# A change to a kernel

A Trainium2 kernel in Tile. Each change is traced through the code before it is run; then its result is given, and at the end why.

## The inputs

From the reference program:

~~~python
D_MODEL = 1024
BATCH = 1
SEQ = 2048
DEPTH = 1
DEC_BATCH = 8
DEC_SEQ = 4
PAST_LEN = 16384
PAGE_SIZE = 128
D_MIX = D_MODEL
GLA_WIDTH = D_MIX // 2
GLA_HEADS = 4
GLA_DK = GLA_WIDTH // 2 // GLA_HEADS
GLA_DV = GLA_WIDTH // GLA_HEADS
GLA_RANK = 16
GLA_TAU = 16.0
GLA_CHUNK = 64
SGU_WIDTH = D_MIX - GLA_WIDTH
SGU_HEADS = 4
SGU_DH = SGU_WIDTH // SGU_HEADS
SGU_CHUNK = 128
N_MEM = 256
MEM_HEADS = 4
MEM_DH = D_MODEL // MEM_HEADS
D_FF = 2816
CONV_W = 3
EPS = 1e-6
QK_COLS = GLA_HEADS * GLA_DK
SPLIT_SIZES = (QK_COLS, QK_COLS, GLA_WIDTH, GLA_WIDTH, GLA_RANK, SGU_WIDTH, SGU_WIDTH)
D_IN = 2 * QK_COLS + 2 * GLA_WIDTH + GLA_RANK + 2 * SGU_WIDTH
kernel_name = "hymba_gla_sgu_mem_convffn_step"
_drawn_inputs = setup_inputs
def setup_inputs(seed: int = 0) -> dict:
    key = jax.random.key(seed)
    ks = iter(jax.random.split(key, 40))
    nrm = lambda shape, s=1.0: jax.random.normal(next(ks), shape, jnp.float32) * s
    L = DEPTH
    return {
        "x_prompt": nrm((BATCH, SEQ, D_MODEL)),
        "x_sample": nrm((DEC_BATCH, DEC_SEQ, D_MODEL)),
        "mem_prompt": nrm((BATCH, N_MEM, D_MODEL)),
        "state_gla": nrm((L, DEC_BATCH, GLA_HEADS, GLA_DK, GLA_DV), 0.5),
        "state_conv": nrm((L, DEC_BATCH, CONV_W - 1, D_FF)),
        "cache_mem_k": nrm((L, DEC_BATCH, N_MEM, MEM_HEADS, MEM_DH)),
        "cache_mem_v": nrm((L, DEC_BATCH, N_MEM, MEM_HEADS, MEM_DH)),
        "g_mix": 1.0 + nrm((L, D_MODEL), 0.02),
        "w_in": nrm((L, D_MODEL, D_IN), D_MODEL ** -0.5),
        "w_alpha": nrm((L, GLA_RANK, QK_COLS), GLA_RANK ** -0.5),
        "b_alpha": nrm((L, QK_COLS), 0.02),
        "g_gla_out": 1.0 + nrm((L, GLA_HEADS, GLA_DV), 0.02),
        "g_sgu": 1.0 + nrm((L, SGU_HEADS, SGU_DH), 0.02),
        "w_s": nrm((L, SGU_HEADS, SGU_CHUNK, SGU_CHUNK), 0.5 * SGU_CHUNK ** -0.5),
        "b_s": 1.0 + nrm((L, SGU_HEADS, SGU_CHUNK), 0.02),
        "w_out": nrm((L, D_MIX, D_MODEL), D_MIX ** -0.5),
        "g_x": 1.0 + nrm((L, D_MODEL), 0.02),
        "g_mem": 1.0 + nrm((L, D_MODEL), 0.02),
        "wq_x": nrm((L, D_MODEL, D_MODEL), D_MODEL ** -0.5),
        "wk_x": nrm((L, D_MODEL, D_MODEL), D_MODEL ** -0.5),
        "wv_x": nrm((L, D_MODEL, D_MODEL), D_MODEL ** -0.5),
        "wo_x": nrm((L, D_MODEL, D_MODEL), D_MODEL ** -0.5),
        "g_ffn": 1.0 + nrm((L, D_MODEL), 0.02),
        "w_gate": nrm((L, D_MODEL, D_FF), D_MODEL ** -0.5),
        "w_up": nrm((L, D_MODEL, D_FF), D_MODEL ** -0.5),
        "conv_w": nrm((L, CONV_W, D_FF), CONV_W ** -0.5),
        "conv_b": nrm((L, D_FF), 0.02),
        "w_down": nrm((L, D_FF, D_MODEL), D_FF ** -0.5),
        "g_final": 1.0 + nrm((D_MODEL,), 0.02),
    }
def setup_inputs(seed=0):
    import zlib
    import numpy as np
    out = dict(_drawn_inputs(seed))
    spreads = {}
    factors = {'b_alpha': 6.378,
     'g_gla_out': 6.49,
     'g_sgu': 8.709,
     'b_s': 6.72,
     'g_x': 8.0,
     'g_mem': 2.875,
     'g_ffn': 7.531,
     'conv_b': 17.265,
     'g_final': 20.514}
    for name, (base, spread) in spreads.items():
        noise = np.random.default_rng([zlib.crc32(name.encode()), seed]).standard_normal(out[name].shape)
        drawn = base * np.exp(spread * noise) if base else spread * noise
        out[name] = __import__('jax').numpy.asarray(drawn.astype(out[name].dtype))
    for name, factor in factors.items():
        out[name] = (out[name] * factor).astype(out[name].dtype)
    return out
~~~

## The kernel

This version passes the check below. Parts that the changes do not touch are left out, as marked.

~~~python
from contextlib import ExitStack
from types import SimpleNamespace as NS_
import concourse.bass as bass
import concourse.tile as tile
from concourse import mybir
from concourse.masks import make_identity
from concourse._compat import with_exitstack
F32 = mybir.dt.float32
F32R = mybir.dt.float32r
U8 = mybir.dt.uint8
AF = mybir.ActivationFunctionType
ALU = mybir.AluOpType
# ... lines 13 to 16 left out
D = 1024
KT = 8
DFF = 2816
FT = 22
SB = 512
NSB = 4
NS = 32
# ... lines 24 to 29 left out
Q0, K0, V0, R0, A0, U0, SV0 = 0, 256, 512, 1024, 1536, 1552, 2064
# ... lines 31 to 40 left out
):
# ... lines 42 to 60 left out
    def mps(name):
        return mmp.tile([128, 512], F32, tag="mm", name=name)
# ... lines 63 to 69 left out
    def split_scaled(hi, lo, src, g):
        out = act.activation(hi, src, AF.Copy, scale=g)
# ... lines 72 to 74 left out
    def behind(first, then):
        tc.add_manual_dep(then.ins, first.ins.name, in_turn, reason="in turn")
    def mm3(ps, wh, wl, xh, xl, first, last):
        out = pe.matmul(ps, wh, xh, start=first, stop=False)
        pe.matmul(ps, wh, xl, start=False, stop=False)
        pe.matmul(ps, wl, xh, start=False, stop=last)
# ... lines 81 to 83 left out
    def wload(w, k0, nk, m0, mw, name):
        raw = wraw(name)
        r3 = raw[:, :nk * mw].rearrange("p (k m) -> p k m", k=nk)
        nc.sync.dma_start(r3, w[k0 * 128:(k0 + nk) * 128, m0:m0 + mw].rearrange("(k p) m -> p k m", p=128))
# ... lines 88 to 149 left out
    def seven_tokens(a, b, H, name, apart=False):
# ... lines 151 to 153 left out
        one = U(f"w1{name}", F32R)
# ... lines 155 to 158 left out
        if apart:
# ... lines 160 to 163 left out
        for nm, src, first, second in (("b", b, "A12", "S4"), ("u", t24, "S2", "A22"), ("t", t13, "S1", "S3")):
            if nm == "t":
                h, l, c = th, tl, slice(H if apart else 0, 2 * H)
# ... lines 167 to 177 left out
    def seven_step(plain, sums, get_xs, H, use, name, early=False, then=None):
        seq = ("A11", "S1", "A12", "S2", "S3", "S4", "A22") if early else ("A11", "S2", "S1", "S3", "A12", "S4", "A22")
        joint = 2 * H <= 512 and not early
        units, at = [], {}
        for nm in seq:
# ... lines 183 to 186 left out
            elif nm not in at:
# ... lines 188 to 191 left out
        def fn(*ws):
# ... lines 193 to 195 left out
            xs = get_xs()
            last = len(xs) - 1
# ... lines 198 to 200 left out
            def prod(nm, k0, k1):
                if nm not in ps:
# ... lines 203 to 205 left out
                    else:
                        ps[nm] = (mps if early and len(ps) > 3 else acc)(f"a_{name}{nm}"), 0
                bank, i = ps[nm]
                for k in range(k0, k1):
                    mm3(bank[:, i * H:(i + 1) * H], half(nm, 0, k), half(nm, 1, k), *xs[k][nm], k == 0, k == last)
# ... lines 211 to 214 left out
            if early:
                for nm in seq:
                    prod(nm, 0, last)
            for nm in seq:
                prod(nm, last if early else 0, last + 1)
# ... lines 220 to 223 left out
                elif nm == "S2":
                    dve.tensor_tensor(q3, got(nm), q0, ALU.add)
                    if early:
                        c11()
                elif nm == "S3":
# ... lines 229 to 236 left out
                elif nm == "A12" and not early:
                    c11()
                elif nm == "S4" and not joint:
                    dve.tensor_tensor(q1, got(nm), q1, ALU.add)
                elif nm == "A22":
# ... lines 242 to 246 left out
        return Step(fn, units)
# ... lines 248 to 250 left out
    def flush(before=None):
# ... lines 252 to 260 left out
        ps = mps(f"bcp_{name}")
# ... lines 262 to 315 left out
    sum4 = const([128, NS], "sum4")
    dve.tensor_reduce(sum4, ident.rearrange("p (g t) -> p t g", g=4), AX.X, ALU.add)
# ... lines 318 to 324 left out
    def load_cols(name, *vectors):
        rows = U(f"rows{name}")
        at = {}
        r0 = 0
        for nm, src in vectors:
            n = src.shape[0]
            nc.sync.dma_start(rows[r0:r0 + n, :128], src)
            at[nm] = r0
            r0 += n
        ps = mps(f"colps{name}")
        pe.transpose(ps[:, :r0], rows[:r0, :128], ident[:r0, :r0])
# ... lines 336 to 382 left out
    def sample_conv():
# ... lines 384 to 393 left out
    class Step:
        def __init__(self, fn, units=()):
            self.fn, self.units = fn, list(units)
    def weave(main, *sides):
        out = []
        due = [0.0] * len(sides)
        at = [0] * len(sides)
        for i, m in enumerate(main):
            out.append(m)
            for j, (steps, first, last) in enumerate(sides):
                if i < first:
                    continue
                due[j] = len(steps) * min(1.0, (i - first + 1) / (last - first + 1))
                while at[j] < len(steps) and at[j] < due[j] - 1e-9:
                    out.append(steps[at[j]])
                    at[j] += 1
        for j, (steps, _, _) in enumerate(sides):
            out += steps[at[j]:]
        return out
    def run(steps):
        queue = [(i, u) for i, st in enumerate(steps) for u in st.units]
# ... lines 415 to 418 left out
        for i, st in enumerate(steps):
# ... lines 420 to 427 left out
            st.fn(*ready.pop(i, []))
# ... lines 429 to 450 left out
    def mem_norm():
        xt, ss = mem_st.xt, narrow("mss")
        mem_st.pair = []
        for k2 in range(4):
# ... lines 455 to 461 left out
            for kk in range(2):
                s = slice(kk * 256, (kk + 1) * 256)
                last = split_scaled(hi[:, s], lo[:, s], ps[:, s], gcol("gmem", 2 * k2 + kk))
                mem_st.pair.append((hi[:, s], lo[:, s]))
        for c in range(2):
            for j in range(2):
                behind(last, act.activation(junk, xt[c][j][:, :512], AF.Square,
# ... lines 469 to 472 left out
        ps = mps("mbc")
# ... lines 474 to 521 left out
    def fold_qk(h, j):
# ... lines 523 to 526 left out
        for kk in range(2):
# ... lines 528 to 537 left out
            m0, m1 = slice(0, 256), slice(256, 512)
# ... lines 539 to 549 left out
            dve.tensor_tensor(t13[:, m0], f[:, m0], f[:, m1], ALU.add)
            dve.tensor_tensor(t13[:, m1], e[:, m0], f[:, m0], ALU.subtract)
            dve.tensor_tensor(t24[:, m0], t13[:, m0], e[:, m0], ALU.subtract)
            dve.tensor_tensor(t24[:, m1], e[:, m1], t24[:, m0], ALU.subtract)
            for i, t in enumerate((t13, t24)):
                put(sums[:, 2 * i:2 * i + 2, jj], t[:, :512].rearrange("p (s m) -> p s m", s=2))
    def fold_vo(h, jh, wu):
# ... lines 557 to 559 left out
        wh, wl = wu
        flush()
        for mt in range(2):
            ps = mps(f"vop{h}{jh}{mt}")
            for dt in range(2):
                a = dt * 256 + mt * 128
                mm3(ps, vh[:, a:a + 128], vl[:, a:a + 128], wh[:, dt], wl[:, dt], dt == 0, dt == 1)
            hi, lo = U(f"voh{h}{jh}{mt}", F32R), U(f"vol{h}{jh}{mt}", F32R)
            split(hi[:, :512], lo[:, :512], ps)
            kk = 2 * h + mt
            for x, t in enumerate((hi, lo)):
                put(vod[kk // 4][:, 2 * jh:2 * jh + 2, x, kk % 4],
                    t[:, :512].bitcast(F32).rearrange("p (m c) -> p m c", m=2))
    mem_steps = []
    for nm, w, od in (("k", wk_x, o_mem_k), ("v", wv_x, o_mem_v)):
        od = od[0, 0].rearrange("m h d -> m (h d)")
        for h in range(4):
            mem_steps.append(Step(lambda a, b, nm=nm, h=h, od=od: mem_proj(nm, h, od, a, b),
                                  [(w[0], 4 * j, 4, h * 256, 256, f"w{nm}{h}{j}") for j in range(2)]))
    qk_steps = []
    for h, j in ((2 * i + hh, j) for i in range(2) for j in range(2) for hh in range(2)):
        qk_steps.append(Step(lambda a, h=h, j=j: turn_wq(h, j, a), [wraw_unit(wq_x[0], 4 * j, 4, h * 256, 256, f"wqf{h}{j}")]))
        qk_steps.append(Step(lambda h=h, j=j: fold_qk(h, j)))
    vo_steps = [Step(lambda a, h=h, jh=jh: fold_vo(h, jh, a), [(wo_x[0], 2 * h, 2, jh * 512, 512, f"wof{h}{jh}")])
                for h in range(4) for jh in range(2)]
    def chunks_of(sample):
        return [(0, 272), (272, 272)] if sample else [(0, 512)]
    def wmake(w, k0, nk, m0, mw, name, dst, u):
        def load():
            raw = wload(w, k0, nk, m0, mw, name)
            hi, lo = wsplit(raw, name)
            seven_make(raw, hi, lo, *dst, u, name)
            return hi, lo
        return load
    def fm_step(w, m0, get_xs, sample, evac, name, make=None):
        def fn(*ws):
            xs = get_xs()
            for mm in range(2):
                ms = slice(mm * 128, (mm + 1) * 128)
                for ci, (c0, cw) in enumerate(chunks_of(sample)):
                    ps = acc(f"a_{name}{mm}{ci}")
                    for k in range(8):
                        wh, wl = ws[k // 4]
                        mm3(ps[:, :cw], wh[:, k % 4, ms], wl[:, k % 4, ms], xs[k][0][:, c0:c0 + cw],
                            xs[k][1][:, c0:c0 + cw], k == 0, k == 7)
                    evac(mm, ps[:, :cw], c0, cw)
# ... lines 606 to 612 stand in the diff
            if j == 1:
                ps["q"] = mps(f"t_{name}q")
            for k, raw in reversed(held):
                pe.matmul(ps["q"][hr[k % 4]], sxg[:, k * NS:(k + 1) * NS], raw, start=j == 1, stop=j == 3)
            held.clear()
            if j == 3:
                ps["t"] = T_(f"t_{name}t")
                act.activation(ps["t"][:, :512], ps["q"], AF.Copy)
        def fn(j, wu):
            xs = get_xs()
            raw, wh, wl = wu
            if sample:
                held.extend((2 * j + kk, raw[:, kk]) for kk in range(2))
                if j % 2:
                    spread(j)
            for c in range(4):
                cs = slice(c * 128, (c + 1) * 128)
                if j == 0:
                    ps[c] = acc(f"t_{name}{c}")
                for kk in range(2):
                    k = 2 * j + kk
# ... lines 634 to 649 stand in the diff
        xr = x_sample.rearrange("b t d -> (b t) d")
        def load(c):
            src = x_prompt[0, s * SB + c * 128:s * SB + (c + 1) * 128, :] if c < 4 else xr
            n = 128 if c < 4 else NS
            row = []
            for j in range(2):
                t = (X if c < 4 else U)(f"x{s}_{c}{j}")
                nc.sync.dma_start(t[:n, :512], src[:, j * 512:(j + 1) * 512])
                act.activation(junk[:n], t[:n, :512], AF.Square, accum_out=B.xss[:n, 5 * j + c:5 * j + c + 1])
                row.append(t)
            B.xt[c] = row
        def first():
            B.xss, B.xrs, B.xt = narrow(f"xss{s}"), narrow(f"xrs{s}"), {}
            B.h = [U(f"h{s}_{k}") for k in range(8)]
            B.xs = []
            load(0)
            load(1)
            if sample:
                load(4)
        def trans(half, k2):
            ps = mps(f"xt{s}_{half}{k2}")
            for kk in range(2):
                k = 2 * k2 + kk
                for c in range(2):
                    pe.transpose(ps[:, kk * 256 + c * 128:kk * 256 + (c + 1) * 128],
                                 B.xt[2 * half + c][k // 4][:, (k % 4) * 128:(k % 4 + 1) * 128], ident)
            for kk in range(2):
                dst = B.h[2 * k2 + kk][:, half * 256:(half + 1) * 256]
                src = ps[:, kk * 256:(kk + 1) * 256]
                if kk:
                    act.activation(dst, src, AF.Copy)
                else:
                    dve.tensor_copy(dst, src)
        def second():
            load(2)
            load(3)
        def smp():
            sp = mps(f"xts{s}")
            for k in range(8):
                pe.transpose(sp[:, k * NS:(k + 1) * NS],
                             B.xt[4][k // 4][:NS, (k % 4) * 128:(k % 4 + 1) * 128], ident[:NS, :NS])
            for k in range(8):
                dve.tensor_copy(B.h[k][:, SB:TM], sp[:, k * NS:(k + 1) * NS])
        def rstd():
            dve.tensor_tensor(B.xss[:, 0:4], B.xss[:, 0:4], B.xss[:, 5:9], ALU.add)
# ... lines 695 to 700 left out
        def xn(k):
            hi, lo = U(f"xh{s}_{k}", F32R), U(f"xl{s}_{k}", F32R)
            split_scaled(hi[:, :T], lo[:, :T], B.h[k][:, :T], gcol("gmix", k))
            B.xs.append((hi, lo))
# ... lines 705 to 707 left out
        if sample:
            out.append(smp)
        out += [lambda k2=k2: trans(1, k2) for k2 in range(4)]
        out += [lambda k=k: xn(k) for k in range(8)] + [rstd, bcast]
        return [Step(f) for f in out]
    def carry_sample(B, prev):
        def fn():
            for k in range(8):
                pool.tensor_tensor(B.h[k][:, SB:TM], prev.h[k][:, SB:TM], smp.d[:, k * NS:(k + 1) * NS], ALU.add)
        return Step(fn)
    def proj_steps(B):
        s, sample = B.s, B.mix_sample
        T = TM if sample else SB
        nt = 5 if sample else 4
        w = w_in[0]
        xs = lambda: B.xs
        def ev_tm(key, f):
            def evac(ps, c, n):
                if c == 0:
                    B.__dict__[key] = [U(f"{key}{s}{c}") for c in range(nt)]
                f(B.__dict__[key][c][:n, :512], ps, B.xrs[:n, c:c + 1])
            return evac
        def ev_fm(key, i0, f):
            def evac(mm, ps, c0, cw):
                i = i0 + mm
                if c0 == 0:
                    B.__dict__.setdefault(key, {})[i] = U(f"{key}{s}{i}")
                f(B.__dict__[key][i][:, c0:c0 + cw], ps, B.xbc[:, c0:c0 + cw])
            return evac
        scaled = lambda o, i, f: dve.tensor_scalar(o, i, f, None, ALU.mult)
        times = lambda o, i, f: dve.tensor_tensor(o, i, f, ALU.mult)
        def gelu_times(o, i, f):
            dve.tensor_tensor(o, i, f, ALU.mult)
            act.activation(o, o, AF.Gelu_apprx_tanh)
        def a_fn():
            B.aT = T_(f"aT{s}")
            for ci, (c0, cw) in enumerate(chunks_of(sample)):
                ps = mps(f"ap{s}{ci}")
                for k in range(8):
                    pe.matmul(ps[hr[k % 4], :cw], wa[:, k], B.h[k][:, c0:c0 + cw], start=k < 4, stop=k >= 4)
                act.activation(B.aT[:, c0:c0 + cw], ps[:, :cw], AF.Copy)
        out = tm_steps(w, SV0, xs, sample, ev_tm("sv", lambda o, i, f: act.activation(o, i, AF.Gelu_apprx_tanh, scale=f)), f"ws{s}")
        out.append(Step(a_fn))
        out.append(fm_step(w, K0, xs, sample, ev_fm("k", 0, times), f"wk{s}"))
        out.append(fm_step(w, Q0, xs, sample,
# ... lines 753 to 759 stand in the diff
            act.activation(junk[:n, :128], src[:n, h * 128:(h + 1) * 128], AF.Square,
                           accum_out=ss[:n, c * 4 + h:c * 4 + h + 1])
    def rstd_of20(rs, ss, sample, inv):
        rstd_of(rs[:, :16], ss[:, :16], 128, 16, inv)
        if sample:
            rstd_of(rs[:NS, 16:20], ss[:NS, 16:20], NS, 4, inv)
    def sgu_steps(B):
        s, sample = B.s, B.mix_sample
        T = TM if sample else SB
        nt = 5 if sample else 4
        def stats():
            B.sss, B.srs = narrow(f"sss{s}", 20), narrow(f"srs{s}", 20)
            for c in range(nt):
                norm_of(B.sv[c], B.sss, c, 128 if c < 4 else NS)
            rstd_of20(B.srs, B.sss, sample, 1.0 / 128)
            B.cat = [None] * 8
        def scale(c):
            n = 128 if c < 4 else NS
            v3 = B.sv[c][:n, :512].rearrange("p (h d) -> p h d", h=4)
            dve.tensor_tensor(v3, v3, B.srs[:n, 4 * c:4 * c + 4].unsqueeze(2).broadcast_to([n, 4, 128]), ALU.mult)
            if c == 4:
                gb, so = T_("gsgub"), T_("svo")
                nc.sync.dma_start(gb[:NS, :512], g_sgu.rearrange("o h d -> (o h d)").partition_broadcast(NS))
                pool.tensor_tensor(so[:NS, :512], B.sv[4][:NS, :512], gb[:NS, :512], ALU.mult)
                nc.sync.dma_start(o_sgu_v[0].rearrange("b t h d -> (b t) (h d)"), so[:NS, :512])
        def mix(h):
            hs_ = slice(h * 128, (h + 1) * 128)
            ps = mps(f"zp{s}{h}")
            for c in range(4):
                B.last_mix = pe.matmul(ps[:, c * 128:(c + 1) * 128], B.sv[c][:, hs_], wsT[:, h, :], start=True, stop=True)
            z = T_(f"z{s}{h}")
            g = gcol("gsgu", h)
            dve.scalar_tensor_tensor(z[:, :SB].rearrange("p (c i) -> p c i", c=4),
                                     ps.rearrange("p (c i) -> p c i", c=4), g,
                                     bsb[:, hs_].unsqueeze(1).broadcast_to([128, 4, 128]), ALU.mult, ALU.add)
            if sample:
                ps = mps(f"zps{s}{h}")
                pe.matmul(ps[:, :NS], B.sv[4][:NS, hs_], wss[:, h, :], start=True, stop=True)
                dve.scalar_tensor_tensor(z[:, SB:TM].rearrange("p (c i) -> p c i", i=4),
                                         ps[:, :NS].rearrange("p (c i) -> p c i", i=4), g,
                                         bsb[:, h * 128:h * 128 + 4].unsqueeze(1).broadcast_to([128, 8, 4]),
                                         ALU.mult, ALU.add)
            pool.tensor_tensor(z[:, :T], z[:, :T], B.u[h][:, :T], ALU.mult)
            hi, lo = U(f"ch{s}{4 + h}", F32R), U(f"cl{s}{4 + h}", F32R)
            split(hi[:, :T], lo[:, :T], z[:, :T], pool)
            B.cat[4 + h] = (hi, lo)
        out = [stats] + [lambda c=c: scale(c) for c in range(nt)] + [lambda h=h: mix(h) for h in range(4)]
        return [Step(f) for f in out]
# ... lines 808 to 812 left out
    def gla_steps(B):
        s, sample = B.s, B.mix_sample
# ... lines 815 to 817 left out
        def gates():
# ... lines 819 to 837 left out
            for f, kw in ((AF.Abs, {}), (AF.Exp, {"scale": -1.0}), (AF.Ln, {"bias": 1.0})):
# ... lines 839 to 855 left out
        def diag(p):
# ... lines 857 to 866 left out
            for hh in range(2):
                P = U(f"P{s}{p}{hh}")
                for c in range(4):
                    act.activation(P[:, c * 128:(c + 1) * 128], ident, AF.Copy, scale=dgs[:, c * 2 + hh:c * 2 + hh + 1])
                if sample:
                    act.activation(P[:NS, SB:TM], ident[:NS, :NS], AF.Copy, scale=dgs[:NS, 8 + hh:9 + hh])
                B.P[2 * p + hh] = P
        def level(p, l):
# ... lines 875 to 883 left out
            if l > 0:
                dve.tensor_tensor(e[:, :Tl].rearrange("p (n w) -> p n w", w=2 * half), b3,
                                  b3[:, :, half - 1:half].broadcast_to([128, nb, 2 * half]), ALU.subtract)
                act.activation(el, el, AF.Exp, scale=-1.0)
# ... lines 888 to 971 left out
        def chunks(p, i):
# ... lines 973 to 975 left out
            for j in range(2):
                c = 2 * i + j
                cs = slice(c * 128, (c + 1) * 128)
                for hh in range(2):
# ... lines 980 to 982 left out
                    B.last_o = pe.matmul(ps[:, os_], B.qz[h][:, cs], B.S[p][c], start=False, stop=True)
# ... lines 984 to 986 left out
        def smp(p):
# ... lines 988 to 1016 left out
            pe.matmul(ps[:NS, :256], sum4, ot[:, :256], start=True, stop=True)
# ... lines 1018 to 1029 left out
            o3 = B.o[c][:n, :512].rearrange("p (h d) -> p h d", h=4)
            dve.tensor_tensor(o3, o3, B.ors[:n, 4 * c:4 * c + 4].unsqueeze(2).broadcast_to([n, 4, 128]), ALU.mult)
        def back(h):
            hs_ = slice(h * 128, (h + 1) * 128)
            ps = mps(f"otp{s}{h}")
            for c in range(4):
                pe.transpose(ps[:, c * 128:(c + 1) * 128], B.o[c][:, hs_], ident)
            hi, lo = U(f"ch{s}{h}", F32R), U(f"cl{s}{h}", F32R)
            split_scaled(hi[:, :SB], lo[:, :SB], ps, gcol("ggla", h))
            if sample:
                ps = mps(f"otps{s}{h}")
                pe.transpose(ps[:, :NS], B.o[4][:NS, hs_], ident[:NS, :NS])
                split_scaled(hi[:, SB:TM], lo[:, SB:TM], ps[:, :NS], gcol("ggla", h))
            B.cat[h] = (hi, lo)
        out = [gates, lambda: cums(0)]
        for p in range(2):
            out.append(lambda p=p: diag(p))
            if p == 0:
                out.append(lambda: cums(1))
            out += [lambda p=p, l=l: level(p, l) for l in range(7)]
            out.append(lambda p=p: decay(p))
            out += [lambda p=p: states(p)] + [lambda p=p, i=i: chunks(p, i) for i in range(2)]
            if sample:
                out.append(lambda p=p: smp(p))
        tail = [lambda c=c: onorm(c) for c in range(nt)] + [lambda c=c: gate(c) for c in range(nt)]
        tail += [lambda h=h: back(h) for h in range(4)]
        return [Step(f) for f in out], [Step(f) for f in tail]
    def out_proj_steps(B, unit, src, g, name, sample, first, finished, keep=None, seven=False,
                       whole=False):
        s = B.s
        T = TM if finished else SB
        TH = SB if keep else T
        open_ = {}
        def half(m2, k0, last, begin=True, end=True):
            def fn(wu):
                wh, wl = wu
                x = src()
                if m2 == 0 and last:
                    B.hn, B.sq = [], None
                for i in range(2):
                    m = 2 * m2 + i
                    ms = slice(i * 128, (i + 1) * 128)
                    for ci, (c0, cw) in enumerate(chunks_of(sample)):
                        cs = slice(c0, c0 + cw)
                        ps = acc(f"a_{name}{s}{k0}{m}{ci}") if begin else open_.pop(m)
# ... lines 1075 to 1085 stand in the diff
                            open_[m] = ps
                    if last:
                        finish(m)
            return Step(fn, [unit(k0, m2)])
        def finish(m):
            if seven:
                t = T_(f"{name}g{s}{m}")
                act.activation(t[:, :TH], B.h[m][:, :TH], AF.Copy, scale=gcol(g, m))
                if m % 2:
                    B.hn.append(seven_tokens(B.even, t, TH // 2, f"{name}{s}{m}", name == "wo" and m == 7))
                else:
                    B.even = t
            else:
                hi, lo = U(f"{name}h{s}{m}", F32R), U(f"{name}l{s}{m}", F32R)
                split_scaled(hi[:, :TH], lo[:, :TH], B.h[m][:, :TH], gcol(g, m))
                B.hn.append((hi, lo))
            if keep:
                dve.tensor_scalar(keep()[:, m * NS:(m + 1) * NS], B.h[m][:, SB:TM], gcol(g, m), None, ALU.mult)
            t = T_(f"{name}q{s}{m}")
            act.activation(t[:, :T], B.h[m][:, :T], AF.Square)
            if m == 0:
                B.sq = U(f"{name}sq{s}")
                pool.tensor_copy(B.sq[:, :T], t[:, :T])
            else:
                pool.tensor_tensor(B.sq[:, :T], B.sq[:, :T], t[:, :T], ALU.add)
        def stat():
            ps = mps(f"{name}ss{s}")
            rs = narrow(f"{name}rs{s}")
            for c in range(5 if finished else 4):
                n = 128 if c < 4 else NS
                pe.matmul(ps[:n, c:c + 1], B.sq[:, c * 128:c * 128 + n], ones[:, 0:1], start=True, stop=True)
            rstd_of(rs[:, :4], ps[:, :4], 128, 4, 1.0 / D)
            if finished:
                rstd_of(rs[:NS, 4:5], ps[:NS, 4:5], NS, 1, 1.0 / D)
            B.rs = rs
        second = 4 - first
        if whole:
            out = [half(m2, first, False, end=False) for m2 in (0, 1)]
            out += [half(m2, second, True, begin=False) for m2 in (0, 1)]
            for m2 in (2, 3):
                out += [half(m2, first, False, end=False), half(m2, second, True, begin=False)]
            return out[:2], out[2:], Step(stat)
        out = [half(m2, second, True) for m2 in range(4)]
        out.insert(3, half(3, first, False))
        return [half(m2, first, False) for m2 in range(3)], out, Step(stat)
    def attention_steps(B):
        s, sample = B.s, B.mix_sample
        B.ao = [None] * 8
        B.p = {}
# ... lines 1135 to 1145 left out
        def score(i, nm):
            plain, sums = q7d[i]
            def fn(wu):
                wh, wl = wu
                if nm == "A11":
                    B.p[i], B.ps = [None] * 4, {}
                ps = B.ps[nm] = acc(f"sc{s}{i}{nm}")
                for c in range(2):
                    cs = slice(c * 128, (c + 1) * 128)
                    for k in range(4):
                        xh, xl = B.hn[k][nm]
                        mm3(ps[:, c * 256:(c + 1) * 256], xh[:, cs], xl[:, cs], wh[:, k], wl[:, k], k == 0, k == 3)
                q = B.p[i]
                plus = lambda o, nm, b: dve.tensor_tensor(q[o][:, :512], B.ps[nm], q[b][:, :512], ALU.add)
                if nm == "A11":
                    q[0] = T_(f"p{s}{i}0")
                    act.activation(q[0][:, :512], ps, AF.Copy)
                elif nm == "S2":
                    q[3], q[1] = T_(f"p{s}{i}3"), T_(f"p{s}{i}1")
                    plus(3, "S2", 0)
                    plus(0, "A12", 0)
                    plus(1, "S1", 3)
                    soften(i, 0)
                elif nm == "S3":
                    q[2] = T_(f"p{s}{i}2")
                    plus(2, "S3", 3)
                    plus(3, "S3", 1)
                    soften(i, 3)
                elif nm == "S4":
                    plus(1, "S4", 1)
                    soften(i, 1)
                elif nm == "A22":
                    plus(2, "A22", 2)
                    soften(i, 2)
# ... lines 1180 to 1185 left out
            return Step(fn, [load])
        def soften(i, j):
# ... lines 1188 to 1191 left out
            for c in range(2):
                pt = p[:, c * 256:(c + 1) * 256]
                act.activation(pt, pt, AF.Exp, bias=mx[:, c:c + 1], scale=B.rp[:, c0 + c:c0 + c + 1],
# ... lines 1195 to 1208 left out
        return Step(scales), [score(i, nm) for i in range(2) for nm in SEQ], [Step(lambda h=h: turn(h)) for h in range(4)]
    smp = NS_()
    def sample_steps():
# ... lines 1212 to 1218 left out
        def project(w, of, got, name):
            st = {}
            def part(m, j, raw):
                if m % 2 == 0 and j == 0:
                    st["ps"] = mps(f"{name}p{m}")
# ... lines 1224 to 1226 left out
                if m % 2 and j:
                    t = T_(f"{name}t{m}")
                    dve.tensor_copy(t[:, :512], st["ps"])
                    if m == 1:
                        st["f"] = mps(f"{name}f")
                    for i in range(4):
                        a = ((m // 2) * 4 + i) * NS
                        pe.matmul(st["f"][:, a:a + NS], t[:, i * 128:(i + 1) * 128], sum4, start=True, stop=True)
                    if m == 3:
                        got(st["f"])
            return [Step(lambda a, m=m, j=j: part(m, j, a), [wraw_unit(w, 4 * j, 4, m * 256, 256, f"{name}{m}{j}")])
# ... lines 1238 to 1247 left out
        def rows(cache, bb, j, name):
            c = []
            for mt in range(2):
                t = X(f"{name}{bb}{j}{mt}")
                nc.sync.dma_start(t[:, :512], cache[0, bb, mt * 128:(mt + 1) * 128, 2 * j:2 * j + 2].rearrange("m h d -> m (h d)"))
                c.append(t)
            return c
        def keys(bb, j):
            kc = rows(cache_mem_k, bb, j, "kc")
# ... lines 1257 to 1280 left out
        def soft():
# ... lines 1282 to 1286 left out
            act.activation(pt[:, :256], sc[:, :256], AF.Exp, bias=mx[:, 0:1], scale=smp.rp, accum_out=mx[:, 1:2])
# ... lines 1288 to 1294 left out
        def values(bb, j):
            cur["v", j] = rows(cache_mem_v, bb, j, "vc")
# ... lines 1297 to 1321 left out
        return (project(wq_x[0], lambda k: smp.x[:, k * NS:(k + 1) * NS], got_q, "sq") + [Step(f) for f in out]
                + project(wo_x[0], of_o, got_o, "so"))
    def ffn_steps(B, last=False):
        s, sample = B.s, B.ffn_sample
# ... lines 1326 to 1345 left out
        def gate(j):
            def evac(mm, ps, c0, cw):
                f = 2 * j + mm
                if c0 == 0:
                    cur["g", f] = gate_tile(f)
                gate_put(dve, f, ps, c0, cw)
                if c0 + cw >= SB:
                    conv(f)
            return fm_step(w_gate[0], j * 256, lambda: B.hn, sample, evac, f"wg{s}{j}", w7d["g", j])
# ... lines 1355 to 1369 left out
        def conv(f):
            g, gs3 = cur.pop(("g", f))
            pool.tensor_copy(carry[:, f, :], g[:, SB:SB + 2])
            w0, w1, w2, cb = gcol("cw", f), gcol("cw", FT + f), gcol("cw", 2 * FT + f), gcol("cb", f)
            c = T_(f"c{s}{f}")
            act.activation(c[:, :SB], g[:, 2:SB + 2], AF.Identity, bias=cb, scale=w2)
            dve.scalar_tensor_tensor(c[:, :SB], g[:, 1:SB + 1], w1, c[:, :SB], ALU.mult, ALU.add)
            dve.scalar_tensor_tensor(c[:, :SB], g[:, 0:SB], w0, c[:, :SB], ALU.mult, ALU.add)
            if sample:
                pool.tensor_copy(sct[:, f, :].rearrange("p (b t) -> p b t", t=2), gs3[:, :, 4:6])
                cs3 = c[:, SB:TM].rearrange("p (b i) -> p b i", i=4)
                act.activation(cs3, gs3[:, :, 2:6], AF.Identity, bias=cb, scale=w2)
                dve.scalar_tensor_tensor(cs3, gs3[:, :, 1:5], w1, cs3, ALU.mult, ALU.add)
# ... lines 1383 to 1386 left out
        def upp(j):
            def evac(mm, ps, c0, cw):
                f = 2 * j + mm
                if c0 == 0:
                    acts[f] = (U(f"acth{s}{f}", F32R), U(f"actl{s}{f}", F32R))
                c = cur[f]
                hi, lo = acts[f]
                cs = slice(c0, c0 + cw)
                dve.tensor_tensor(c[:, cs], ps, c[:, cs], ALU.mult)
                split(hi[:, cs], lo[:, cs], c[:, cs])
            return fm_step(w_up[0], j * 256, lambda: B.hn, sample, evac, f"wup{s}{j}", w7d["u", j])
# ... lines 1398 to 1419 left out
        def last_rows(*ws):
# ... lines 1421 to 1425 left out
            early = None
            def finish(c, ss):
                for j in range(2):
                    y = cur["free"] if (c, j) == (2, 1) else T_(f"y{s}{c}{j}")
                    if c == 3 and j == 0:
                        act.activation(y[:, :512], early[:, :512], AF.Copy, scale=ss[:, 3:4])
                    else:
                        out = dve.scalar_tensor_tensor(y[:, :512], cur["ht", c, j][:, :512], ss[:, 3:4],
                                                       gfin[j][:, :512], ALU.mult, ALU.mult)
                        if "added" in cur:
                            behind(cur["added"], out)
                    nc.sync.dma_start(y_prompt[0, s * SB + c * 128:s * SB + (c + 1) * 128, j * 512:(j + 1) * 512], y[:, :512])
            ready = []
            for c in range(4):
                cs = slice(c * 128, (c + 1) * 128)
                ss = narrow(f"yss{s}{c}")
                for j in range(2):
# ... lines 1443 to 1455 left out
                    if c == 3 and j == 0:
                        early = U("yg")
                        pool.tensor_tensor(early[:, :512], y[:, :512], gfin[0][:, :512], ALU.mult)
                dve.tensor_tensor(ss[:, 2:3], ss[:, 0:1], ss[:, 1:2], ALU.add)
                last = rstd_of(ss[:, 3:4], ss[:, 2:3], 128, 1, 1.0 / D)
# ... lines 1461 to 1463 left out
            cur["added"] = last
            for one in ready:
                finish(*one)
        def down(f0, nf, m):
            nm = 8 // nf
            def fn(wu):
                wh, wl = wu
                for mm in range(nm):
                    ms = slice(mm * 128, (mm + 1) * 128)
                    for ci, (c0, cw) in enumerate(chunks_of(sample)):
                        ps = acc(f"d{s}{f0}{m + mm}{ci}")
                        cs = slice(c0, c0 + cw)
                        for k in range(nf):
                            hi, lo = acts[f0 + k]
                            mm3(ps[:, :cw], wh[:, k, ms], wl[:, k, ms], hi[:, cs], lo[:, cs], k == 0, k == nf - 1)
                        dve.tensor_tensor(B.h[m + mm][:, cs], ps[:, :cw], B.h[m + mm][:, cs], ALU.add)
                if m + nm == 8:
                    for k in range(nf):
                        del acts[f0 + k]
            name = f"wd{s}{f0}{m}"
            return Step(fn, [wready(wdd[f0, m], name) if s else
# ... lines 1485 to 1487 left out
        for f0, nf in GROUPS:
# ... lines 1489 to 1492 left out
            if last and nf == 2:
                pend = [Step(lambda j=j: turn_h(j)) for j in range(2)]
                pend.append(Step(last_rows, [wready(wdd[f0, 4 * j], f"wd{s}{f0}{j}") for j in range(2)]))
            else:
                pend = [down(f0, nf, m) for m in range(0, 8, 8 // nf)]
        return Step(start), main, pend
    def final_steps(B):
        s, sample = B.s, B.ffn_sample
# ... lines 1501 to 1512 left out
            for j in range(2):
                ps = mps(f"yp{s}{c}{j}")
                for i in range(4):
                    pe.transpose(ps[:n, i * 128:(i + 1) * 128], B.h[4 * j + i][:, c * 128:c * 128 + n], ident)
                act.activation(junk[:n], ps[:n], AF.Square, accum_out=ss[:n, j:j + 1])
                pss.append(ps)
            dve.tensor_tensor(ss[:n, 2:3], ss[:n, 0:1], ss[:n, 1:2], ALU.add)
            rstd_of(ss[:n, 3:4], ss[:n, 2:3], n, 1, 1.0 / D)
            for j in range(2):
                y = T_(f"y{s}{c}{j}")
                dve.scalar_tensor_tensor(y[:n, :512], pss[j][:n], ss[:n, 3:4], gfin[j][:n, :512], ALU.mult, ALU.mult)
                nc.sync.dma_start(dst[:, j * 512:(j + 1) * 512], y[:n, :512])
        return [Step(lambda c=c: part(c)) for c in range(5 if sample else 4)]
    def conv_out_steps(src, n, dst, name):
        def part(j):
            nf = min(4, FT - 4 * j)
            ps = mps(f"{name}p{j}")
            for i in range(nf):
                pe.transpose(ps[:n, i * 128:(i + 1) * 128], src[:, 4 * j + i, :], ident)
            t = T_(f"{name}t{j}")
            dve.tensor_copy(t[:n, :nf * 128], ps[:n, :nf * 128])
            nc.sync.dma_start(dst[:, j * 512:j * 512 + nf * 128], t[:n, :nf * 128])
        return [Step(lambda j=j: part(j)) for j in range(6)]
    blocks = []
    for s in range(NSB):
        B = NS_()
        B.s, B.mix_sample, B.ffn_sample = s, s == SAMPLE_MIX, s == SAMPLE_FFN
        blocks.append(B)
    load_cols("a", ("gmem", tiles_of(g_mem)), ("gmix", tiles_of(g_mix)))
    mem_load()
    steps = [Step(mem_norm)]
    norm = norm_in_steps(blocks[0])
    steps += weave(mem_steps, (norm, 0, 11), ([Step(late_constants)], 2, 2))
    after = []
    for s, B in enumerate(blocks):
        proj = proj_steps(B)
        gla, gtail = gla_steps(B)
        nlast = 4 if B.mix_sample else 3
        sgu_st = sgu_steps(B)
        nst = len(sgu_st) - 4
        keep = None
        if B.mix_sample:
            def keep():
                if not hasattr(smp, "x"):
                    smp.x = U("smpx")
# ... lines 1558 to 1566 stand in the diff
        steps += w2 + [stat, scales]
        steps += weave(sc + x1, (turns[:2], 8, 9), (turns[2:3], 13, 13), (turns[3:], 14, 14))
        fstart, fmain, flast = ffn_steps(B, s == NSB - 1)
        B.xstat = xstat.fn
        steps += x2 + ([xstat, fstart] if s == 0 else [])
        sides = []
        if B.mix_sample:
            sides.append((sample_steps(), 1, len(fmain) - 5))
        if s + 1 == NSB:
            ncs = conv_out_steps(carry, 2, o_state_conv[0, 0], "nc")
            sides.append((ncs[:4], 30, 36))
        steps += weave(fmain[:-4], *sides)
        if s + 1 < NSB:
            after = final_steps(B)
            nxt = blocks[s + 1]
            norm = norm_in_steps(nxt)
            if nxt.ffn_sample:
                norm.append(carry_sample(nxt, B))
            steps += weave(fmain[-4:] + flast, (norm, 0, 4))
            if B.ffn_sample:
                after += conv_out_steps(sct, 16, o_state_conv_s[0].rearrange("b t f -> (b t) f"), "ncs")
        else:
            steps += fmain[-4:-2] + flast[:1] + fmain[-2:] + ncs[4:] + flast[1:]
            after = []
    run(steps + after)
_INS = ["x_prompt", "x_sample", "mem_prompt", "state_gla", "state_conv", "cache_mem_k", "cache_mem_v",
        "g_mix", "w_in", "w_alpha", "b_alpha", "g_gla_out", "g_sgu", "w_s", "b_s", "w_out",
        "g_x", "g_mem", "wq_x", "wk_x", "wv_x", "wo_x",
        "g_ffn", "w_gate", "w_up", "conv_w", "conv_b", "w_down", "g_final"]
_OUTS = [(1, 2048, 1024), (8, 4, 1024), (1, 1, 4, 64, 128), (1, 1, 2, 2816), (1, 1, 256, 4, 256),
         (1, 1, 256, 4, 256), (1, 8, 4, 64, 128), (1, 8, 2, 2816), (1, 8, 4, 4, 128)]
def kernel(**inputs):
    import numpy as _np
    import concourse.bacc as _bacc
    import concourse.tile as _tile
    from concourse import mybir as _mybir
    from concourse.bass_utils import run_bass_kernel_spmd as _run
    nc = _bacc.Bacc("TRN2", target_bir_lowering=False, num_devices=1)
    arrays, args = {}, []
    for name in _INS:
        a = _np.ascontiguousarray(inputs[name])
        arrays[f"in_{name}_dram"] = a
        args.append(nc.dram_tensor(f"in_{name}_dram", a.shape, _mybir.dt.from_np(a.dtype), kind="ExternalInput").ap())
    for i, shape in enumerate(_OUTS):
        args.append(nc.dram_tensor(f"out_{i}_dram", shape, F32, kind="ExternalOutput").ap())
# ... lines 1612 to 1615 left out
~~~

## The check

Each version is built for the chip and then run in the instruction-level simulator with its race detector on. The run must end, and the outputs must be finite and agree with the reference within bounds. A version can fail by a data race, a semaphore race, a deadlock, NaN or inf, wrong values, a read of memory that it has not written, or a refusal by the build. The simulator fills memory that was never written with NaN and refuses most reads of bytes that still belong to an earlier tile. Tile gives a tile its slot at its first write; tiles of one tag take their slots in the order in which the code first writes them, while other ready work may be reordered; a deadlock over slots is found when the kernel is built.

## Change 1, to the kernel above

~~~diff
--- before.py
+++ after.py
@@ -606,7 +606,7 @@
         if make is not None:
             return Step(fn, [wmake(w, 4 * j, 4, m0, 256, f"{name}{j}", make, j) for j in range(2)])
         return Step(fn, [(w, 4 * j, 4, m0, 256, f"{name}{j}") for j in range(2)])
-    def tm_steps(w, m0, get_xs, sample, evac, name):
+    def tm_steps(w, m0, get_xs, sample, evac, name, apart=None):
         ps = {}
         held = []
         def spread(j):
@@ -634,16 +634,21 @@
                     mm3(ps[c], xs[k][0][:, cs], xs[k][1][:, cs], wh[:, kk], wl[:, kk], k == 0, k == 7)
                 if j == 3:
                     evac(ps[c], c, 128)
-            if sample and j == 3:
-                ps[4] = mps(f"t_{name}4")
-                pe.matmul(ps[4][:NS], sum4, ps["t"][:, :512], start=True, stop=True)
-                evac(ps[4][:NS], 4, NS)
+            if sample and j == 3 and not apart:
+                rows()
+        def rows():
+            ps[4] = mps(f"t_{name}4")
+            mm = pe.matmul(ps[4][:NS], sum4, ps["t"][:, :512], start=True, stop=True)
+            if apart:
+                behind(apart(), mm)
+            evac(ps[4][:NS], 4, NS)
         def unit(j):
             def load():
                 raw = wload(w, 2 * j, 2, m0, 512, f"{name}{j}")
                 return raw, *wsplit(raw, f"{name}{j}")
             return load
-        return [Step(lambda wu, j=j: fn(j, wu), [unit(j)]) for j in range(4)]
+        out = [Step(lambda wu, j=j: fn(j, wu), [unit(j)]) for j in range(4)]
+        return out + [Step(rows)] if apart else out
     def norm_in_steps(B):
         s, sample = B.s, B.mix_sample
         T = TM if sample else SB
@@ -753,7 +758,8 @@
                            ev_fm("q", 0, lambda o, i, f: dve.scalar_tensor_tensor(o, i, 0.125, f, ALU.mult, ALU.mult)), f"wq{s}"))
         out += tm_steps(w, V0, xs, sample, ev_tm("v", scaled), f"wv{s}")
         out += [fm_step(w, U0 + h * 128, xs, sample, ev_fm("u", h, gelu_times), f"wu{s}{h}") for h in (0, 2)]
-        out += tm_steps(w, R0, xs, sample, ev_tm("r", lambda o, i, f: act.activation(o, i, AF.Silu, scale=f)), f"wr{s}")
+        out += tm_steps(w, R0, xs, sample, ev_tm("r", lambda o, i, f: act.activation(o, i, AF.Silu, scale=f)), f"wr{s}",
+                        (lambda: B.last_mix) if sample else None)
         return out
     def norm_of(src, ss, c, n):
         for h in range(4):
@@ -1075,11 +1081,8 @@
                         for k in range(4):
                             mm = mm3(ps[:, :cw], wh[:, k, ms], wl[:, k, ms], x[k0 + k][0][:, cs], x[k0 + k][1][:, cs],
                                      begin and k == 0, end and k == 3)
-                            if name == "wo" and s and not last and k == 0:
-                                if whole and m == 2:
-                                    behind(B.last_o, mm)
-                                elif not whole and m == ci == 0:
-                                    behind(B.last_mix, mm)
+                            if name == "wo" and s and whole and not last and (m, k) == (2, 0):
+                                behind(B.last_o, mm)
                         if end:
                             dve.tensor_tensor(B.h[m][:, cs], ps[:, :cw], B.h[m][:, cs], ALU.add)
                         else:
@@ -1558,9 +1561,9 @@
                 return smp.x
         w1, w2, stat = out_proj_steps(B, lambda k0, m2, s=s: (w_out[0], k0, 4, m2 * 256, 256, f"wo{s}{k0}{m2}"),
                                       lambda B=B: B.cat, "gx", "wo", B.mix_sample, 4, B.mix_sample, keep, seven=True, whole=not B.mix_sample)
-        early = [] if s else [Step(sample_conv)]
+        early = [Step(sample_conv)] if B.ffn_sample else []
         folds = [(qk_steps, 0, 10), (vo_steps, 11, 19)] if s == 0 else []
-        steps += weave(proj + w1, *folds, (after, 0, 5), (sgu_st[:1], 6, 6), (early, 9, 9), (sgu_st[1:nst], 11, 11), (sgu_st[nst:nst + 2], 12, 13), (sgu_st[nst + 2:], 16, 16), (gla[:1], 4, 4), (gla[1:2], 6, 6), (gla[2:12], 8, 10), (gla[12:-nlast], 10, 13), (gla[-nlast:], 16, 16), (gtail, 16, 18))
+        steps += weave(proj + w1, *folds, (after, 0, 5), (sgu_st[:1], 6, 6), (early, 1, 1), (sgu_st[1:nst], 11, 11), (sgu_st[nst:nst + 2], 12, 13), (sgu_st[nst + 2:], 16, 16), (gla[:1], 4, 4), (gla[1:2], 6, 6), (gla[2:12], 8, 10), (gla[12:-nlast], 10, 13), (gla[-nlast:], 16, 16), (gtail, 16 + B.mix_sample, 18 + B.mix_sample))
         scales, sc, turns = attention_steps(B)
         x1, x2, xstat = out_proj_steps(B, lambda k0, m2, s=s: wready(vod[k0 // 4][:, m2], f"wx{s}{k0}{m2}"),
                                        lambda B=B: B.ao, "gffn", "wx", False, 0, B.ffn_sample, seven=s > 0, whole=True)
~~~

### Trace

1. The hunks, in order.
 - `tm_steps` gains `apart=None`.
 - The sample tail of `fn` (bank `ps[4]` from `mps`, read of the `T_` tile `ps["t"]`, evacuation of row tile 4) becomes `rows()`. It is called inline, or added as a fifth step when `apart` is given; then `behind(apart(), mm)` adds an ordering edge.
 - `proj_steps` passes `lambda: B.last_mix` for the `R0` projection of the sample block only.
 - `half` in `out_proj_steps` loses the edge from `B.last_mix` to the first `wo` matmul and keeps the `B.last_o` edge for `whole`.
 - `early` moves `sample_conv` from block 0, index 9, to the `ffn_sample` block, index 1.
 - `gtail` moves by one index in the sample block.

2. Calling conventions. `rows` is defined after `fn` inside `tm_steps`, but `fn` runs only when `run` calls it, so the closure is bound. `Step(rows)` has no units and `st.fn(*ready.pop(i, []))` calls it with no arguments, which matches. `return out + [Step(rows)] if apart else out` parses as `(out + [...]) if apart else out`. For the other three sample cases (`sv`, `v`, and any call without `apart`) `if sample and j == 3 and not apart` calls `rows()` in the old place, and `if apart` skips the edge. `pe.matmul(...)` is already used as a value with `.ins`: `B.last_mix = pe.matmul(...)` was passed to `behind`. The new `mm` is the same kind of object.

3. Indices for the sample block. `proj`: sv 0-3, `a_fn` 4, k 5, q 6, v 7-10, u 11-12, r 13-16, and now `rows` 17. `w1` has three steps when `whole` is false: 18, 19, 20. Is `B.last_mix` set when `apart()` is evaluated? `sgu_st` has 1+5+4 = 10 entries and `nst` is 6. Entries 6 and 7 (mix 0, 1) come at 12 and 13, entries 8 and 9 (mix 2, 3) at `16, 16`. In `weave`, for i = 16, the main step is appended and then all sides due, so mix 3 precedes main step 17. The attribute exists and belongs to this `B`, since `proj_steps(B)` binds it as a parameter. This closes on `(sgu_st[nst + 2:], 16, 16)`.

4. Can the new edge close a cycle? It goes from mix 3's c = 3 matmul to the `rows` matmul, both on TensorE and in code order. Mix 3 reads `B.sv`, `wsT` and writes a `zp` bank; none of these is a product of `rows`, whose result goes only to `B.r[4]`. The multiply in `mix` reads `B.u`, not `B.r`. No data edge comes back.

5. Who reads `B.r[4]`? The row tiles are made as names by `evac` at c == 0 in step 16 (nt = 5), and tile 4 is written by `evac(ps[4][:NS], 4, NS)` in step 17. The consumer side is in `tail`, whose bodies are partly left out. `gtail` has 5 + 5 + 4 = 14 entries. With `(gtail, 17, 19)`, at i = 17 main step 17 is appended first, then entries up to 14/3, that is 5 entries: onorm 0-4. At i = 18 up to 9.33, so 10 entries, gates 0-4. At i = 19 the remaining four `back` steps. Gate 4 is traced after `rows`; had `gtail` stayed at 16, the onorms would merely have come sooner. No read of an unwritten tile.

6. Consumers of `B.cat`. `w1` has first = 4 and reads cat[4..7], all set by mix 3 at index 16, before index 18. `w2` reads cat[0..3], set by `back` at index 19, and `steps += w2` follows the whole weave. Non-sample blocks have 17 + 2 = 19 main entries, indices 0-18, and `16 + False` leaves `gtail` at 16 to 18 as before.

7. `ps["t"]` now lives longer. It is written by `act.activation(ps["t"][:, :512], ps["q"], AF.Copy)` in step 16 and read in step 17. Between them stand mix 2 and 3 and `gla[-4:]`: states(1), chunks(1, 0), chunks(1, 1), smp(1). Could those exhaust the `T_` slots while `ps["t"]` holds one? Its reader sits behind the `mm`-tagged banks of those steps, so exhaustion would be a cycle. Slots come from a pool of free ones, so a long-lived tile costs one slot and does not block rotation. The printed `T_` tiles there are z2 and z3, each finished once `split(..., z[:, :T], pool)` has read it. The pool depth and the tiles of `smp` are left out. `score` keeps four `p` tiles per i alive: p of i = 0 until turns at indices 8, 9, when i = 1 has begun with `q[0]`. So at least five coexist in the kernel's printed parts. One extra slot is plausible, but the sum cannot be formed.

8. Other lives prolonged: `B.xrs` (scale of the Silu) and the late first write of `B.r[4]`. `B.xrs` is one narrow tile held over the same stretch. The next block's `norm` that creates another `xrs` comes only in the FFN weave. `B.r[4]` takes its slot later than before, which lowers pressure during smp(1). PSUM: `ps["q"]` is still read by the copy in step 16, so only that bank's release matters and it is unchanged; `ps[4]` is taken and released inside `rows`.

9. PSUM accumulation in `rows`: a single matmul with `start=True, stop=True` into its own `mps` tile, `[:NS]` over 512 fp32 columns, one bank. The Trainium skill's PSUM page says a `first_mm` matmul clears the written-bits of its bank and quadrants only; no open group shares this tile. ScalarE reads it afterwards under a tracked dependency. The operands `sum4` [128, 32] and a [128, 512] tile are unchanged.

10. The removed edge in `half`. `behind` records an in-turn ordering between two TensorE instructions. Does correctness hang on it? The `wo` matmul reads the cat pairs and the split weights and writes its `acc` bank, all tracked as tile accesses. Any data order remains; only scheduling changes. The kept condition for `whole`, m = 2, k = 0 is the same as `whole and m == 2` under `k == 0`. `B.last_o` was set at index 16, before `w1` at 17.

11. `sample_conv`. Its body is left out. By `conv(f)` and `conv_out_steps(sct, 16, ...)`, sample convolution state is used in the FFN of the `ffn_sample` block. Does any earlier block need it? `conv` touches `sct` and `gs3` only under `if sample`, with `sample = B.ffn_sample`. The new step comes at index 1 of that same block's projection weave, well before `fmain`. The sct output is in that block's `after`, which runs in the next block. So the preload precedes its reader. `weave` with an empty `early` adds nothing. At index 1 it shares the time with `after` steps of the previous block, which take `mps` and `T_` tiles and complete in themselves, as `final_steps` shows.

12. Prefetch in `run` works from a list of units by step number, built after weaving. The additional unitless step shifts numbers uniformly; units keep their order. The lookahead rule is left out.

13. Weighing. Names, trace order and written-before-read hold everywhere printed. The riskiest new access is the late read of `ps["t"]` in `rows`, after smp(1); tile tracking protects it from overwriting, and its order after mix 3 is closed by `(sgu_st[nst + 2:], 16, 16)`. What remains is a deadlock over `T_` slots, for which no printed line gives evidence. The forecast is a pass.

Verdict before the run: it passes the check (chance of passing: 82 in 100).

### Result

The version passed the check. It also gave the right result on a Trainium2 chip.

## Why change 1 passed

A near version read memory that it had not written, or went out of bounds:

~~~text
RuntimeError: Attempt to read data for sbuf tensor r14_9667 (id: 1457) accessed memory that's potentially conflicting with
  - xh1_6_8018 (line 54, id: 1250)
~~~

From that version to this one:

~~~diff
--- before.py
+++ after.py
@@ -1564,5 +1564,5 @@
         early = [Step(sample_conv)] if B.ffn_sample else []
         folds = [(qk_steps, 0, 10), (vo_steps, 11, 19)] if s == 0 else []
-        steps += weave(proj + w1, *folds, (after, 0, 5), (sgu_st[:1], 6, 6), (early, 1, 1), (sgu_st[1:nst], 11, 11), (sgu_st[nst:nst + 2], 12, 13), (sgu_st[nst + 2:], 16, 16), (gla[:1], 4, 4), (gla[1:2], 6, 6), (gla[2:12], 8, 10), (gla[12:-nlast], 10, 13), (gla[-nlast:], 16, 16), (gtail, 16, 18))
+        steps += weave(proj + w1, *folds, (after, 0, 5), (sgu_st[:1], 6, 6), (early, 1, 1), (sgu_st[1:nst], 11, 11), (sgu_st[nst:nst + 2], 12, 13), (sgu_st[nst + 2:], 16, 16), (gla[:1], 4, 4), (gla[1:2], 6, 6), (gla[2:12], 8, 10), (gla[12:-nlast], 10, 13), (gla[-nlast:], 16, 16), (gtail, 16 + B.mix_sample, 18 + B.mix_sample))
         scales, sc, turns = attention_steps(B)
         x1, x2, xstat = out_proj_steps(B, lambda k0, m2, s=s: wready(vod[k0 // 4][:, m2], f"wx{s}{k0}{m2}"),
~~~

The weak place is the split of `rows` from the fourth `R0` step. `rows` is the only writer of row tile 4 of `B.r`, through `evac(ps[4][:NS], 4, NS)`. In the sample block the `R0` steps are main entries 13 to 16 and `rows` is 17. `weave` appends a main entry before the sides due with it. With `(gtail, 16, 18)`, 14 tail entries give 14/3, so entries 0 to 4 (onorm 0 to 4) are traced at 16, ahead of `rows`. The gates already follow it at 17.

`16 + B.mix_sample, 18 + B.mix_sample` moves the whole tail behind `rows`. That shift is the only difference from the near version. There, a read of `r14` (key r, block 1, tile 4) met bytes of `xh1_6`, a scaled input (`split_scaled` with `gmix`) of the same block. Only the five onorm entries change sides of `rows`, so the reader is likely onorm 4; its body is left out.

The deciding rule comes from the check: a tile gets its slot at its first write, and most reads of bytes that still belong to an earlier tile are refused. In the kernel before the change the write stood inline in entry 16, ahead of the tail.

The trace in hindsight. The forecast was right. Step 5 decided it: with the tail from 17, `rows` is traced before all 14 tail entries, and this holds whatever their bodies read.

Step 5 is false in "had `gtail` stayed at 16, the onorms would merely have come sooner": exactly that version read `r14` before it was written. Step 2 is false in "the other three sample cases": `tm_steps` is called for two others, `sv` and `v`. Step 13 named `ps["t"]` as the riskiest access; the run points to `r14`.

Steps 7, 11 and 12 rested partly on left-out lines: the `T_` depth, `sample_conv` and the lookahead in `run`. The pass settles the deadlock doubt over `T_` slots for this version.

To carry over. When the write of one tile is split off into a later step of a woven list, recount which side entries fall before that step, and move the whole consumer group behind it, including entries whose bodies cannot be seen.
